# A change to a kernel

A Trainium2 kernel in raw Bass. Each change is traced through the code before it is run; then its result is given, and at the end why.

## The inputs

From the reference program:

~~~python
D_MODEL = 1024
BATCH = 1
SEQ = 256
DEPTH = 2
D_FF = 2816
DN_HEADS = 4
DN_HEAD_DIM = 128
DN_KEY_DIM = DN_HEADS * DN_HEAD_DIM
DN_VAL_DIM = DN_HEADS * DN_HEAD_DIM
DN_CONV = 4
DN_CHUNK = 64
CV_CHANNELS = 512
CV_KERNEL = 31
MLA_HEADS = 4
MLA_Q_LORA = 384
MLA_KV_LORA = 256
MLA_NOPE = 128
MLA_ROPE = 64
MLA_V = 128
ATTN_BLOCK = 128
ROPE_THETA = 10000.0
N_BRANCHES = 3
DEEPNORM_ALPHA = (2 * DEPTH) ** 0.25
DEEPNORM_BETA = (8 * DEPTH) ** -0.25
NORM_EPS = 1e-5
IN_SIZES = (DN_KEY_DIM, DN_KEY_DIM, DN_VAL_DIM, DN_VAL_DIM, DN_HEADS, DN_HEADS,
            2 * CV_CHANNELS, MLA_Q_LORA, MLA_KV_LORA, MLA_ROPE, N_BRANCHES * D_MODEL)
D_IN = sum(IN_SIZES)
N_MIXERS = 2
CONV_WIDTH = 3
ATTN_GROUPS = ((128, 1), (512, 4), (2048, 16))
N_GROUPS = len(ATTN_GROUPS)
HEADS_PER_GROUP = 5
HEAD_DIM = 64
ATTN_WIDTH = N_GROUPS * HEADS_PER_GROUP * HEAD_DIM
N_EXPERTS = 8
TOP_K = 2
D_FF_EXPERT = 2816
RMS_EPS = 1e-6
N_EVEN = (DEPTH + 1) // 2
N_ODD = DEPTH // 2
def setup_inputs(seed=0):
    out = dict(first_inputs(seed))
    for name, value in second_inputs(seed + 1).items():
        if name != "x":
            out[name + "_2"] = value
    return out
def setup_inputs(seed=0):
    import zlib
    import numpy as np
    out = dict(_drawn_inputs(seed))
    spreads = {}
    factors = {'b_gate': 8.0,
     'dn_a_log': 2.888,
     'dn_norm_w': 18.223,
     'cv_glu_b': 7.794,
     'cv_dw_b': 6.033,
     'cv_ln_g': 8.0,
     'cv_ln_b': 8.0,
     'cv_b_pw2': 4.579,
     'mla_q_norm_w': 8.0,
     'mla_kv_norm_w': 8.0}
    for name, (base, spread) in spreads.items():
        noise = np.random.default_rng([zlib.crc32(name.encode()), seed]).standard_normal(out[name].shape)
        drawn = base * np.exp(spread * noise) if base else spread * noise
        out[name] = jnp.asarray(drawn.astype(out[name].dtype))
    for name, factor in factors.items():
        out[name] = (out[name] * factor).astype(out[name].dtype)
    return out
~~~

## The kernel

This version passes the check below. Parts that the changes do not touch are left out, as marked.

~~~python
from contextlib import ExitStack
import numpy as np
import concourse.bass as bass
from concourse import mybir
F32 = mybir.dt.float32
F32R = mybir.dt.float32r
I32 = mybir.dt.int32
ALU = mybir.AluOpType
ACT = mybir.ActivationFunctionType
AX = mybir.AxisListType
P = 128
SEQ, D, DEPTH = 256, 1024, 2
TT = SEQ // P
KD = D // P
# ... lines 15 to 53 left out
    + [("z", [("w_in", 0, D, C_Z, 520)]),
       ("lora", [("w_in", 0, D, C_CQ, PANEL)]),
       ("lora", [("w_in", 0, D, C_CQ + PANEL, C_GATE - C_CQ - PANEL)])]
    + [("gate", [("w_in", 0, D, C_GATE + PANEL * i, PANEL)]) for i in range(GATE_PANELS)]
    + [("cv_out", [("cv_w_pw2", 0, CV, 0, D)]),
       ("dn_out", [("dn_w_o", 0, HEADS * HD, 0, D)]),
       ("mla_up", [("mla_w_uq", 0, QL, 0, HEADS * (NOPE + ROPE)), ("mla_w_ukv", 0, KVL, 0, HEADS * (NOPE + VD))]),
       ("mla_out", [("mla_w_o", 0, HEADS * VD, 0, D)]),
       ("out", [("w_out", 0, D // 2, 0, D)]),
       ("out", [("w_out", D // 2, D // 2, 0, D)])])
SECOND_PANELS = (
    [("conv_in", [("conv_w_in_2", 0, D, PANEL * i, PANEL)]) for i in range(6)]
    + [("conv_out", [("conv_w_out_2", 0, D // 2, 0, D)]), ("conv_out", [("conv_w_out_2", D // 2, D // 2, 0, D)])]
    + [("qk", [("attn_w_qkv_2", 0, D, PANEL * i, min(PANEL, 2 * AW - PANEL * i))]) for i in range(4)]
    + [("v", [("attn_w_qkv_2", 0, D, 2 * AW + 480 * i, 480)]) for i in range(2)]
    + [("attn_out", [("attn_w_o_2", 0, PANEL, 0, D)]),
       ("attn_out", [("attn_w_o_2", PANEL, 384, 0, D), ("attn_w_o_2", 896, 64, 0, D)])])
assert len(MIXER_PANELS) == MIX_USES
E_WIDTH, E_STEPS = 512, 6
E_LOADS = 3 * E_STEPS
E_START = (512, 0, 1024, 1536, 2048, 2560)
E_WORDS = KD * E_WIDTH
# ... lines 76 to 82 stand in the diff
def expert_cols(s):
    return min(E_WIDTH, FF - s * E_WIDTH)
def load_number(name):
    return 2 + E_ORDER.index(name)
def slot_loads(name):
    own = [m for m in E_ORDER if E_SLOT[m] == E_SLOT[name]]
    return len(own), own.index(name)
PANEL_WORDS = max(sum(-(-rows // P) * cols for _, rows, cols in [(m, r, c) for m, _, r, _, c in pieces])
                  for _, pieces in MIXER_PANELS + SECOND_PANELS)
def landed(use):
    return 16 * sum(len(MIXER_PANELS[u][1]) for u in range(use % 2, use + 1, 2))
LANDED_LAYER = [landed(MIX_USES - 2), landed(MIX_USES - 1)]
def landed_second(use):
    return DEPTH * LANDED_LAYER[use % 2] + 16 * sum(len(SECOND_PANELS[u][1]) for u in range(use % 2, use + 1, 2))
E_IN = [16 * E_AT] * 3 + [16 * 2 * DEPTH * MOD_UNITS] + [landed_second(len(SECOND_PANELS) - 2), landed_second(len(SECOND_PANELS) - 1)]
assert len(SECOND_PANELS) % 2 == 0
def build(nc, a, out):
    with ExitStack() as ctx:
        def sb(name, shape, dt=F32):
            return ctx.enter_context(nc.sbuf_tensor(name, shape, dt))
        def sem(name):
            return ctx.enter_context(nc.semaphore(name))
        def v3(tile, at, *dims):
            n = int(np.prod(dims))
            piece = tile[:, at:at + n]
            if len(dims) == 1:
                return piece
            names = "abcd"[:len(dims)]
            return piece.rearrange(f"p ({' '.join(names)}) -> p {' '.join(names)}", **dict(zip(names, dims)))
# ... lines 112 to 158 left out
        def parts(at, step, *dims):
            return [v3(ffn_arena, at + j * step, *dims) for j in range(2)]
# ... lines 161 to 163 left out
        slot_x_parts, slot_unit_parts = parts(18432, 1024, KD, P), parts(20480, 512, E_WIDTH // P, P)
# ... lines 165 to 167 left out
        def expert_tile(name, rest=False):
            dims = expert_shape(name)
            if name == "d5":
                return v3(mod_rest if rest else mod_sum, 1024, *dims)
            at = E_WORDS // 2 if name == "u5" else E_SLOT[name] * E_WORDS
# ... lines 173 to 281 left out
        gate_in, up_in, down_in, mod_in = sem("gate_in"), sem("up_in"), sem("down_in"), sem("mod_in")
        gate_done, up_done, down_done = sem("gate_done"), sem("up_done"), sem("down_done")
        gate_high, up_high, down_high = sem("gate_high"), sem("up_high"), sem("down_high")
# ... lines 285 to 290 left out
        panel_used = sem("panel_used")
# ... lines 292 to 332 left out
        expert_used, expert_hi, expert_lo = gate_done, gate_high, gate_low
        out_ready, stored = sem("out_ready"), sem("stored")
        def expert_done(i, name, before=False):
            return i * E_LOADS + load_number(name) + 1 - (E_LOADS if before else 0)
        block = ctx.enter_context(nc.Block())
        @block.sync
        def _(sp):
# ... lines 340 to 423 left out
            with sp.Fori(0, DEPTH) as l:
# ... lines 425 to 431 left out
                for use, (_, pieces) in enumerate(MIXER_PANELS):
# ... lines 433 to 437 left out
            for use, (name, pieces) in enumerate(SECOND_PANELS):
                panel_load(pieces, DEPTH * MIX_USES + use, use % 2)
                if name == "conv_out" and use == 7:
                    ffn_loads(by_k(a["ffn_w_gate_2"][0]), by_k(a["ffn_w_up_2"][0]), by_k(a["ffn_w_down_2"][0]), DEPTH * FFN_LAYER)
            first = [a[name][0, 0:1].rearrange("o (k p) n -> p (o k) n", p=P) for name in ("moe_w_gate_2", "moe_w_up_2")]
            c = slice(E_START[0], E_START[0] + E_WIDTH)
            sp.wait_ge(panel_used, 2 + DEPTH * MIX_USES + len(SECOND_PANELS))
            sp.dma_start(expert_tile("g0"), first[0][:, :, c]).then_inc(expert_in[E_SLOT["g0"]], 16)
            sp.wait_ge(grow_done, 4)
            sp.dma_start(expert_tile("u0"), first[1][:, :, c]).then_inc(expert_in[E_SLOT["u0"]], 16)
            sp.wait_ge(plan_ready, 1)
            last_item = sp.value_load(plan[0:1, ITEMS:ITEMS + 1], min_val=3, max_val=ITEMS - 2)
            def expert(i):
                e = sp.value_load(plan[0:1, i:i + 1] if isinstance(i, int) else plan[0:1, bass.ds(i, 1)], min_val=0, max_val=NE - 1)
                return [a[name][0, bass.ds(e, 1)].rearrange("o (k p) n -> p (o k) n", p=P)
                        for name in ("moe_w_gate_2", "moe_w_up_2", "moe_w_down_2")]
            def expert_fetch(i, name, sources):
                s = int(name[1])
                sp.wait_ge(expert_used, E_BASE + expert_done(i, E_AFTER[name], E_ORDER.index(E_AFTER[name]) >= E_ORDER.index(name)))
                source = sources["gud".index(name[0])]
                c = slice(E_START[s], E_START[s] + expert_cols(s))
                src = source[:, c.start // P:c.stop // P, :] if name[0] == "d" else source[:, :, c]
# ... lines 460 to 472 stand in the diff
            for t in range(TT):
                sp.wait_ge(out_ready, t + 1)
                sp.dma_start(out[0, t * P:(t + 1) * P, :], H[:, t, :]).then_inc(stored, 16)
            sp.wait_ge(stored, 16 * TT)
        @block.gpsimd
        def _(pool):
            def keep(tile, op, pattern, base, step, fill):
                pool.drain()
                nc.gpsimd.affine_select(out=tile, in_=tile, pattern=pattern, compare_op=op, fill=fill, base=base,
                                        channel_multiplier=step)
            nc.gpsimd.memset(ident[:], 0.0)
            keep(ident[:], ALU.not_equal, [[-1, P]], 0, 1, 1.0)
            pool.drain().then_inc(const_ready, 1)
            for tile, value in ((ones, 1.0), (causal, 0.0), (prefix, 1.0), (strict, 1.0), (same, 1.0), (in_chunk, 0.0), (level, 1.0)):
                nc.gpsimd.memset(tile[:], value)
            nc.gpsimd.memset(glu_pad[:, :, 0:32], 0.0)
            for j in range(HALF):
                nc.gpsimd.memset(small[:, 160 + j:161 + j], float(np.float32(10000.0) ** np.float32(-j / HALF)))
            keep(causal[:], ALU.is_ge, [[-1, P]], 0, 1, MASKED)
            keep(prefix[:], ALU.is_ge, [[1, P]], 0, -1, 0.0)
            keep(strict[:], ALU.is_ge, [[-1, P]], -1, 1, 0.0)
# ... lines 494 to 541 left out
        def ffn_in(bank, weights):
            for f in range(FB):
                for k in range(KD):
                    last = split_mm(banks[:, bank, f * SEQ:(f + 1) * SEQ], [w[:, k, f * P:(f + 1) * P] for w in weights],
# ... lines 546 to 572 left out
        def ffn_down(pe, n, s, first=False, final=False, units=unit_parts, weights=down_parts, width=SEQ):
            pe.wait_ge(down_low, n + s + 2)
            pe.wait_ge(act_ready, n + s + 1)
            for f in range(FB):
                for t in range(width // P):
                    last = down_block(units, weights, f, t, first and f == 0, final and f == FB - 1)
            last.then_inc(down_done, 1)
        def ffn_pe(pe, n, f):
            pe.wait_ge(x_low, f * 2 + 2)
            ffn_gate(pe, n, 0)
            ffn_up(pe, n, 0)
            ffn_gate(pe, n, 1)
            ffn_up(pe, n, 1)
            ffn_down(pe, n, 0, first=True)
            with pe.Fori(2, NS - 1) as s:
                ffn_gate(pe, n, s)
                ffn_up(pe, n, s)
                ffn_down(pe, n, s - 1)
            ffn_gate(pe, n, NS - 1)
            ffn_up(pe, n, NS - 1)
            ffn_down_last(pe, n)
        def gather_pe(pe, i):
            pe.wait_ge(pick_ready, i + 1)
            for b in range(KD):
                for t in range(TT):
                    last = mm(banks[:, 6 + b // 4, (b % 4) * P:(b % 4 + 1) * P], x_norm[:, t, b * P:(b + 1) * P], pick[:, t, :],
                              start=t == 0, stop=t == TT - 1)
            last.then_inc(gathered, 1)
        def expert_in_pe(pe, i, name, bank, before=False):
            pe.wait_ge(expert_lo, E_BASE + expert_done(i, name, before))
            w = expert_parts(name)
            cols = expert_cols(int(name[1]))
            for k in range(KD):
                last = split_mm(banks[:, bank, 0:cols], [v[:, k, :] for v in slot_x_parts], [v[:, k, :] for v in w], k == 0, k == KD - 1)
            last.then_inc(expert_used, 1)
        def expert_gate_pe(pe, i, s, step):
            pe.wait_ge(silu_done, step)
            expert_in_pe(pe, i, f"g{s}", 4)
        def expert_up_pe(pe, i, s, step):
            pe.wait_ge(unit_ready, step)
            expert_in_pe(pe, i, f"u{s}", 5)
        def expert_turn_pe(pe, s, step):
            pe.wait_ge(unit_ready, step + 2)
# ... lines 616 to 622 stand in the diff
            blocks = expert_cols(s) // P
            for c in range(2):
                for f in range(blocks):
                    last = split_mm(banks[:, c, :], [u[:, f, :] for u in slot_unit_parts], [v[:, f, c * 512:(c + 1) * 512] for v in w],
# ... lines 627 to 633 stand in the diff
            pe.wait_ge(weigh_ready, i + 1)
            pe.wait_ge(sum_done, i * 2 + 2)
            for t in range(TT):
                last = turn(banks[:, 2, t * P:(t + 1) * P], weigh[:, t, :])
            last.then_inc(weigh_turned, 1)
            expert_turn_pe(pe, 0, at)
            expert_up_pe(pe, i, 1, at + 2)
            expert_down_pe(pe, i, 0, at)
            for s in range(2, E_STEPS):
# ... lines 643 to 656 stand in the diff
                pe.wait_ge(x_ready, i + 2)
            for t in range(TT):
# ... lines 659 to 666 stand in the diff
        def mod_pe(pe, m, blocks=range(24)):
            pe.wait_ge(mod_summed, m + 1)
            for b in blocks:
                last = mm(banks[:, 0, b:b + 1], mod_sum[:, b * P:(b + 1) * P], ones[:, 0:1], start=True, stop=True)
            if blocks[-1] == 23:
                last.then_inc(mod_col_done, 1)
        def turn_h(pe, done, mod=None, fill=0):
            for t in range(TT):
                if t == 1 and mod is not None:
                    mod_pe(pe, mod, range(16))
                elif t == 1 and fill:
                    spin(5, fill)
                pe.wait_ge(norm_done, done + t + 1)
                for half in range(2):
                    for j in range(4):
                        b = 4 * half + j
                        last = turn(banks[:, (6, 4)[t] + half, j * P:(j + 1) * P], H[:, t, b * P:(b + 1) * P])
                    last.then_inc(turned, 1)
            if mod is not None:
                mod_pe(pe, mod, range(16, 24))
        act_fn = nc.scalar.activation
        def panel_high(act, n, s, landed_, done, tile, weights, high):
            act.wait_ge(landed_, (n + s) * 16 + 16)
            act.wait_ge(done, n + s + 1)
            for half in halves(tile):
                act_fn(weights[0][:, half, :], tile[:, half, :], ACT.Copy).then_inc(high, 1)
        def halves(tile):
            k = tile.shape[1] // 2
            return slice(0, k), slice(k, 2 * k)
        def gate_act(act, n, s):
            panel_high(act, n, s, gate_in, gate_done, gate_w, gate_parts, gate_high)
        def up_act(act, n, s):
            panel_high(act, n, s, up_in, up_done, up_w, up_parts, up_high)
        def down_act(act, n, s):
            panel_high(act, n, s, down_in, down_done, down_w, down_parts, down_high)
        def turned_tile(t):
            bank = (6, 4)[t]
            return banks[:, bank:bank + 2, :].rearrange("p h (j c) -> p (h j) c", j=4)
        def turned_act(act, before):
            for t in range(TT):
                act.wait_ge(turned, before + 2 * t + 2)
                act_fn(x_parts[0][:, :, t * P:(t + 1) * P], turned_tile(t), ACT.Copy).then_inc(x_high, 1)
        def x_high_act(act, x=x_parts, width=SEQ):
            act.drain()
            for half in halves(HT):
                act_fn(x[0][:, half, :], HT[:, half, 0:width], ACT.Copy).then_inc(x_high, 1)
        def silu_act(act, n, s, width):
            act.wait_ge(gate_done, n + s + 2)
            act.wait_ge(unit_ready, n + s + 1)
            act_fn(ffn_tmp[:, 0:width], banks[:, 4, 0:width], ACT.Silu).then_inc(silu_done, 1)
        def ffn_act(act, n):
            def step(s, final=False):
                silu_act(act, n, s, FB * SEQ)
                if final:
                    panel_high(act, n, s, down_in, gate_done, down_w, last_down_parts, down_high)
                else:
                    gate_act(act, n, s + 1)
                    up_act(act, n, s + 1)
                    down_act(act, n, s)
                act.wait_ge(unit_ready, n + s + 2)
                act_fn((last_unit_parts if final else unit_parts)[0], act_t, ACT.Copy).then_inc(unit_high, 1)
            up_act(act, n, 0)
# ... lines 729 to 742 stand in the diff
            act_fn(ffn_tmp[:, 0:width], banks[:, 4, 0:width], ACT.Silu).then_inc(silu_done, 1)
        def expert_unit_act(act, s, step):
            blocks = expert_cols(s) // P
            act.wait_ge(turned, E_TURNED + step + 1 - E_AT)
            act_fn(slot_unit_parts[0][:, 0:blocks, :], banks[:, 3, 0:blocks * P].rearrange("p (f c) -> p f c", f=blocks),
                   ACT.Copy).then_inc(unit_high, 1)
        def expert_act(act, i, weigh_act, gathered_act, slots_act, last=False):
            at = E_AT + i * E_STEPS
            expert_high_act(act, i, "u1")
            expert_high_act(act, i, "d0")
            weigh_act(i)
            for s in range(1, E_STEPS - 1):
                expert_silu_act(act, i, s, at + s, expert_cols(s))
                expert_unit_act(act, s - 1, at + s - 1)
                expert_high_act(act, i, f"g{s + 1}")
# ... lines 758 to 776 stand in the diff
        def std_act(act, m, eps):
            for t in range(TT):
                act.wait_ge(var_ready, m * TT - TT + t + 1)
                act_fn(spread[:, t, 0:1], moments[:, t, 1:2], ACT.Sqrt, bias=eps).then_inc(std_ready, 1)
        def ht_act(act, before):
            for i in range(4):
                t, half = i // 2, i % 2
                act.wait_ge(turned, before + i + 1)
                act_fn(HT[:, 4 * half:4 * half + 4, t * P:(t + 1) * P],
                       banks[:, (6, 4)[t] + half, :].rearrange("p (b c) -> p b c", b=4), ACT.Copy).then_inc(ht_ready, 1)
        tt, ts, stt = nc.vector.tensor_tensor, nc.vector.tensor_scalar, nc.vector.scalar_tensor_tensor
        def wide(ap, *dims):
            if len(dims) == 2:
                return ap.rearrange("p (a o) -> p a o", o=1).to_broadcast([P, *dims])
            return ap.rearrange("p (a b o) -> p a b o", b=dims[1], o=1).to_broadcast([P, *dims])
        def mod_vec(dve, m, j, cols):
            dve.wait_ge(mod_in, (m * MOD_UNITS + j) * 16 + 16)
            ts(mod_sum[:, cols], mod_w[:, 0, :], misc_col[:, 0:1], None, ALU.mult)
            for k in range(1, KD):
                dve.drain()
                stt(mod_sum[:, cols], mod_w[:, k, :], misc_col[:, k:k + 1], mod_sum[:, cols], ALU.mult, ALU.add)
            dve.drain().then_inc(mod_used, 1)
        def panel_low(dve, n, s, high, tile, weights, low):
            for i, half in enumerate(halves(tile)):
                dve.wait_ge(high, (n + s) * 2 + i + 1)
# ... lines 802 to 809 left out
        def x_low_vec(dve, f, x=x_parts, width=SEQ):
            for i, half in enumerate(halves(HT)):
# ... lines 812 to 822 left out
        def ffn_vec(dve, n, m=None):
            def step(s, final=False):
                if not final:
                    gate_vec(dve, n, s + 1)
                if m is not None and not final:
                    mod_vec(dve, m, s + 1, bass.ds(s * MOD_COLS + MOD_COLS, MOD_COLS))
                elif m is not None:
                    mod_vec(dve, m, NS, slice(NS * MOD_COLS, 3 * D))
                    dve.drain().then_inc(mod_summed, 1)
                dve.drain()
                if final:
                    panel_low(dve, n, s, down_high, down_w, last_down_parts, down_low)
                unit_vec(dve, n, s, FB * SEQ)
                if not final:
                    up_vec(dve, n, s + 1)
                    down_vec(dve, n, s)
                units = last_unit_parts if final else unit_parts
                dve.wait_ge(unit_high, n + s + 1)
                tt(units[1], act_t, units[0].bitcast(F32), ALU.subtract).then_inc(act_ready, 1)
            up_vec(dve, n, 0)
            if m is not None:
                mod_vec(dve, m, 0, slice(0, MOD_COLS))
# ... lines 845 to 856 stand in the diff
            tt(ffn_tmp[:, E_WIDTH:E_WIDTH + width], ffn_tmp[:, 0:width], banks[:, 5, 0:width], ALU.mult).then_inc(unit_ready, 1)
        def expert_rest_vec(dve, s, step):
            blocks = expert_cols(s) // P
            dve.wait_ge(unit_high, step + 1)
            tt(slot_unit_parts[1][:, 0:blocks, :], banks[:, 3, 0:blocks * P].rearrange("p (f c) -> p f c", f=blocks),
               slot_unit_parts[0][:, 0:blocks, :].bitcast(F32), ALU.subtract).then_inc(act_ready, 1)
        def expert_vec(dve, i, last=False):
            at = E_AT + i * E_STEPS
            expert_low_vec(dve, i, "u1")
            expert_low_vec(dve, i, "d0")
            for s in range(1, E_STEPS - 1):
                expert_rest_vec(dve, s - 1, at + s - 1)
                expert_low_vec(dve, i, f"g{s + 1}")
                expert_unit_vec(dve, i, s, at + s, expert_cols(s))
                expert_low_vec(dve, i, f"u{s + 1}")
# ... lines 872 to 882 stand in the diff
                expert_low_vec(dve, i + 1, "g1")
                expert_unit_vec(dve, i, 0, at + E_STEPS, E_WIDTH)
        def layer_norm(dve, m, scale, whole):
            for t in range(TT):
                if t == 0:
                    dve.wait_ge(tile_done, m)
                else:
                    dve.wait_ge(*whole)
                stt(H[:, t, :], H[:, t, :], scale, acc[:, t, :], ALU.mult, ALU.add)
                dve.drain()
                for half in range(2):
                    nc.vector.bn_stats(stats[:, t, half, :], H[:, t, half * 512:(half + 1) * 512])
                dve.drain()
                nc.vector.bn_aggr(moments[:, t, :], stats[:, t, :, :])
                dve.drain().then_inc(var_ready, 1)
                dve.wait_ge(norm_in, m * 32)
                stt(H[:, t, :], H[:, t, :], moments[:, t, 0:1], row_g[:], ALU.subtract, ALU.mult)
                dve.wait_ge(std_ready, m * TT - TT + t + 1)
                nc.vector.reciprocal(spread[:, t, 1:2], spread[:, t, 0:1])
                dve.drain()
                stt(H[:, t, :], H[:, t, :], spread[:, t, 1:2], row_b[:], ALU.mult, ALU.add).then_inc(norm_done, 1)
        def mixer_pe(pe, l):
# ... lines 905 to 911 left out
            def project(tile, c, bank, half):
                for k in range(KD):
                    last = mm(bank[:, half * SEQ:(half + 1) * SEQ], tile[:, k, c:c + P], HT[:, k, :], start=k == 0, stop=k == KD - 1)
                return last
            def projection(use, first_pair):
                tile = v3(panel_ready(use), 0, KD, PANEL)
                for j in range(2):
                    bank = pair_bank(first_pair + j)
                    for half in range(2):
                        last = project(tile, (2 * j + half) * P, bank, half)
# ... lines 922 to 1100 left out
            for b in range(QB + KVB):
                bank = (0, 0, 1, 2, 2)[b]
                at = (0, SEQ, 0, 0, SEQ)[b]
                for t in range(TT):
                    last = turn(banks[:, bank, at + t * P:at + (t + 1) * P], lora[:, t, b * P:(b + 1) * P])
# ... lines 1106 to 1182 left out
        def mixer_act(act, l):
            def copy(out, src):
                return act_fn(out, src, ACT.Copy)
# ... lines 1186 to 1306 left out
            for b in range(QB + KVB):
                bank, at = (0, 0, 1, 2, 2)[b], (0, SEQ, 0, 0, SEQ)[b]
                dst = cqT[:, b, :] if b < QB else ckvT[:, b - QB, :]
                last = act_fn(dst, banks[:, bank, at:at + SEQ], ACT.Identity, scale=pcol[:, ROW_QN + b:ROW_QN + b + 1], bias=0.0)
# ... lines 1311 to 1323 left out
            for h in range(HEADS):
                for i, tile in enumerate((first_s, second_s)):
# ... lines 1326 to 1587 left out
        def _(pe):
# ... lines 1589 to 1721 left out
                                  start=k == 0, stop=k == KD - 1)
                if t == 0:
                    last.then_inc(tile_done, 1)
            pe.drain().then_inc(mix_done, 1)
            pe.drain().then_inc(panel_used, 2)
            norm_pe(3)
            for t in range(TT):
                for k in range(KD):
                    last = mm(banks[:, 6, t * NE:(t + 1) * NE], HT[:, k, t * P:(t + 1) * P], router[:, k, :], start=k == 0, stop=k == KD - 1)
            last.then_inc(route_done, 1)
            spin(5, 3)
            pe.wait_ge(chosen_ready, 1)
            for t in range(TT):
                mm(banks[:, 7, t * NE:(t + 1) * NE], prefix[:], chosen[:, t, :], start=True, stop=t == 0)
                if t:
                    mm(banks[:, 7, t * NE:(t + 1) * NE], ones[:], chosen[:, 0, :], start=False, stop=True)
            for t in range(TT):
                mm(banks[:, 7, 16:16 + NE], ones[:], chosen[:, t, :], start=t == 0, stop=t == TT - 1)
            mm(banks[:, 6, 0:P], ones[:], prefix[:], start=True, stop=True).then_inc(counted, 1)
            spin(5, 10)
            pe.wait_ge(plan_ready, 1)
            last_item = pe.value_load(plan[0:1, ITEMS:ITEMS + 1], min_val=3, max_val=ITEMS - 2)
            gather_pe(pe, 0)
            pe.wait_ge(x_low, FFNS * 2 + 2)
            expert_gate_pe(pe, -1, 0, E_AT + 1)
            expert_up_pe(pe, -1, 0, E_AT + 1)
            with pe.Fori(0, last_item) as i:
                expert_pe(pe, i)
            expert_pe(pe, last_item, True)
        @block.scalar
        def _(act):
            act.drain().then_inc(silu_done, 1)
            act.wait_ge(setup_turned, 1)
            act_fn(mod_bias[:], banks[:, 3, 0:P], ACT.Copy)
            act_fn(misc_col[:, 0:8], banks[:, 3, P:P + 8], ACT.Silu)
            act_fn(misc_col[:, 8:32], banks[:, 3, P + 8:P + 32], ACT.Copy)
            act_fn(small[:, 320:324], banks[:, 3, 160:164], ACT.Copy).then_inc(col_ready, 1)
            with act.Fori(0, DEPTH) as l:
                n = l * FFN_LAYER
                gate_act(act, n, 0)
                turned_act(act, l * 12)
                ffn_act(act, n)
                std_act(act, l * LN_LAYER + 1, 4 * LN_EPS)
                ht_act(act, l * 12 + 4)
                mod_act(act, l * 2)
                mixer_act(act, l)
                std_act(act, l * LN_LAYER + 2, LN_EPS)
                gate_act(act, n + NS, 0)
                turned_act(act, l * 12 + 8)
                ffn_act(act, n + NS)
                std_act(act, l * LN_LAYER + 3, 4 * LN_EPS)
# ... lines 1773 to 1779 left out
            def norm_act(j, high=False):
                rms_act(j)
                for q in range(4):
# ... lines 1783 to 1788 left out
                    if high and q % 2:
                        half = halves(HT)[q // 2]
                        act.drain()
                        act_fn(x_parts[0][:, half, :], HT[:, half, :], ACT.Copy).then_inc(x_high, 1)
                act.wait_ge(grow_done, j + 1)
                for i in range(2):
                    last = act_fn(gate_row[:, i * 512:(i + 1) * 512], banks[:, i, :], ACT.Copy)
                last.then_inc(grow_ready, 1)
            norm_act(0)
            for i in range(8):
                act.wait_ge(pair_done, PAIRS + i + 1)
                dst = b_conv if i < 4 else c_conv
                act_fn(dst[:, 2 * (i % 4):2 * (i % 4) + 2, :], banks[:, 4 + i % 4, :].rearrange("p (a b) -> p a b", a=2), ACT.Copy).then_inc(pair_taken, 1)
# ... lines 1802 to 1806 left out
            for i in range(12):
# ... lines 1808 to 1811 left out
                act_fn(dst, banks[:, 4 + i % 4, 0:cols], ACT.Copy).then_inc(pair_taken, 1)
            def blocks_act(dst, bank, q):
                if q < 3:
                    return act_fn(dst[:, 2 * q:2 * q + 2, :], banks[:, bank, :].rearrange("p (a b) -> p a b", a=2), ACT.Copy)
                act_fn(dst[:, 6, :], banks[:, bank, 0:SEQ], ACT.Copy)
                return act_fn(dst[0:AW % P, 7, :], banks[0:AW % P, bank, SEQ:], ACT.Copy)
            for q in range(8):
                act.wait_ge(a_turned, q + 1)
                blocks_act(a_qT if q < 4 else a_kT, q, q % 4).then_inc(a_qk_ready, 1)
            act.wait_ge(a_max, 1)
            act_fn(a_up, a_up, ACT.Exp)
            for h in range(AH):
                for t in range(TT):
                    i = t * AH + h
                    s = a_s[:, h, 0:P] if t == 0 else a_s[:, h, P:]
                    act_fn(s, s, ACT.Exp, scale=A_SCALE, bias=a_neg[:, i:i + 1], accum_out=a_sum[:, i:i + 1])
                act.drain().then_inc(a_exp, 1)
            for q in range(4):
                act.wait_ge(a_oT_done, q + 1)
                blocks_act(a_oT, 4 + q, q).then_inc(a_oT_ready, 1)
            norm_act(3)
            act.wait_ge(route_exp, 1)
            act_fn(r_exp, r_exp, ACT.Exp).then_inc(route_exp, 1)
            def gathered_act(i):
                act.wait_ge(gathered, i + 1)
                for b in range(KD):
# ... lines 1838 to 1844 stand in the diff
                act.wait_ge(expert_used, E_BASE + expert_done(i, "d5"))
                act_fn(slot_out[:, 512:D], banks[:, 1, :], ACT.Copy).then_inc(slots_taken, 1)
            def weigh_act(i):
                act.wait_ge(weigh_turned, i + 1)
                act_fn(weighT.rearrange("p t c -> p (t c)"), banks[:, 2, 0:SEQ], ACT.Copy).then_inc(weigh_taken, 1)
            expert_high_act(act, -1, "g0")
            expert_high_act(act, -1, "u0")
# ... lines 1852 to 1857 stand in the diff
                expert_act(act, i, weigh_act, gathered_act, slots_act)
            expert_act(act, last_item, weigh_act, gathered_act, slots_act, True)
            rms_act(4)
        @block.vector
        def _(dve):
            for s in (gate_low, up_low, down_low, unit_ready, mod_used):
                dve.drain().then_inc(s, 1)
            dve.wait_ge(setup_in, 16)
            dve.drain().then_inc(norm_done, TT)
            dve.wait_ge(setup_row, 112)
            nc.vector.tensor_copy(small[0:2 * TT, 192:192 + P], small[0:2 * TT, 0:P].bitcast(I32)).then_inc(pos_ready, 1)
            dve.wait_ge(const_ready, 1)
            dve.wait_ge(col_ready, 1)
            with dve.Fori(0, DEPTH) as l:
                n = l * FFN_LAYER
                gate_vec(dve, n, 0)
                turned_vec(dve, l * 2)
                ffn_vec(dve, n, l * 2)
                layer_norm(dve, l * LN_LAYER + 1, 2 * ALPHA, (down_done, n + NS + 1))
                mixer_vec(dve, l)
                layer_norm(dve, l * LN_LAYER + 2, ALPHA, (mix_done, l + 1))
# ... lines 1879 to 1994 left out
            for t in range(TT):
                for i, heads in enumerate((8, AH - 8)):
# ... lines 1997 to 2029 left out
            expert_low_vec(dve, -1, "g0")
# ... lines 2031 to 2074 left out
            dve.drain().then_inc(plan_ready, 1)
            ts(item_expert, item_expert, 1.0, None, ALU.add)
            dve.drain()
            tt(item_hot, by_item(item_expert), by_expert(count_up[:, 0:NE]), ALU.is_equal)
            dve.drain()
            pick_expert(item_pass, first_item)
            tt(item_pass, count_up[:, 0:ITEMS], item_pass, ALU.subtract)
            dve.drain()
            ts(item_pass, item_pass, -1.0, -float(P), ALU.add, ALU.mult)
            for t in range(TT):
                pick_expert(item_slot[:, t, :], token_rank[:, t, :])
                tt(item_slot[:, t, :], item_slot[:, t, :], item_pass, ALU.add)
                pick_expert(item_gate[:, t, :], route[:, t * NE:(t + 1) * NE])
            def weigh_vec(i):
                for t in range(TT):
                    last = ts(weigh[:, t, :], count_up, mod_sum[:, bass.ds(256 + t * ITEMS + i, 1)], mod_sum[:, bass.ds(288 + t * ITEMS + i, 1)],
                              ALU.is_equal, ALU.mult)
                last.then_inc(weigh_ready, 1)
            def pick_vec(i):
                for t in range(TT):
                    last = ts(pick[:, t, :], count_up, mod_sum[:, bass.ds(256 + t * ITEMS + i, 1)], None, ALU.is_equal)
                last.then_inc(pick_ready, 1)
            dve.drain().then_inc(sum_done, 2)
            last_item = dve.value_load(plan[0:1, ITEMS:ITEMS + 1], min_val=3, max_val=ITEMS - 2)
            pick_vec(0)
            expert_low_vec(dve, -1, "u0")
            x_low_vec(dve, FFNS, slot_x_parts, P)
            weigh_vec(0)
            pick_vec(1)
            expert_low_vec(dve, 0, "g1")
            expert_unit_vec(dve, -1, 0, E_AT, E_WIDTH)
            def sum_vec(i):
                for t in range(TT):
                    dve.wait_ge(scattered, i * 2 + t + 1)
                    b = (2, 6)[t]
                    tt(experts_sum[:, t, :], experts_sum[:, t, :], banks[:, b:b + 2, :].rearrange("p b c -> p (b c)"), ALU.add).then_inc(sum_done, 1)
            with dve.Fori(0, last_item) as i:
                expert_vec(dve, i)
                sum_vec(i)
                weigh_vec(i + 1)
                pick_vec(i + 2)
                dve.drain()
            expert_vec(dve, last_item, True)
            sum_vec(last_item)
            dve.drain()
            residual(3, experts_sum)
            dve.wait_ge(norm_in, NORMS * 32 + 16)
            for t in range(TT):
                dve.wait_ge(std_ready, (NORMS + 4) * TT + t + 1)
                nc.vector.reciprocal(spread[:, t, 1:2], spread[:, t, 0:1])
                dve.drain()
# ... lines 2126 to 2147 left out
~~~

## The check

Each version is built for the chip and then run in the instruction-level simulator with its race detector on. The run must end, and the outputs must be finite and agree with the reference within bounds. A version can fail by a data race, a semaphore race, a deadlock, NaN or inf, wrong values, a read of memory that it has not written, or a refusal by the build. The simulator fills memory that was never written with NaN and refuses most reads of bytes that still belong to an earlier tile.

## Change 1, to the kernel above

~~~diff
--- before.py
+++ after.py
@@ -76,7 +76,7 @@
 E_AT = (2 * DEPTH + 1) * NS
 E_BASE = E_AT + 1
 E_TURNED = 4 * (DEPTH * 3 + 4)
-E_ORDER = ["g1", "u1", "d0", "g2", "u2", "d1", "g3", "u3", "d2", "g4", "u4", "d3", "g5", "u5", "d4", "d5", "g0", "u0"]
+E_ORDER = ["g1", "u1", "d0", "g2", "u2", "d1", "g3", "u3", "d2", "g4", "u4", "d3", "g5", "u5", "d4", "g0", "d5", "u0"]
 E_SLOT = dict(g1=0, u1=1, d0=2, g2=3, u2=0, d1=1, g3=2, u3=3, d2=0, g4=1, u4=2, d3=3, g5=0, u5=4, d4=1, d5=5, g0=2, u0=3)
 E_AFTER = dict(g1="u5", u1="d4", d0="g0", g2="u0", u2="g1", d1="u1", g3="d0", u3="g2", d2="u2", g4="d1", u4="g3", d3="u3",
                g5="d2", u5="d2", d4="g4", d5="d5", g0="u4", u0="d3")
@@ -460,13 +460,14 @@
                 sp.dma_start(expert_tile(name), src).then_inc(expert_in[E_SLOT[name]], 16)
             with sp.Fori(0, last_item) as i:
                 sources = expert(i)
-                for name in E_ORDER[:16]:
+                for name in E_ORDER[:15]:
                     expert_fetch(i, name, sources)
-                sources = expert(i + 1)
-                for name in E_ORDER[16:]:
-                    expert_fetch(i, name, sources)
+                following = expert(i + 1)
+                expert_fetch(i, "g0", following)
+                expert_fetch(i, "d5", sources)
+                expert_fetch(i, "u0", following)
             sources = expert(last_item)
-            for name in E_ORDER[:16]:
+            for name in E_ORDER[:15] + ["d5"]:
                 expert_fetch(last_item, name, sources)
             sp.wait_ge(norm_done, (DEPTH * LN_LAYER + 1) * TT)
             sp.dma_start(row_b[:], row(a["final_g_2"].rearrange("(o d) -> o d", o=1))).then_inc(norm_in, 16)
@@ -616,7 +617,7 @@
             for f in range(expert_cols(s) // P):
                 last = turn(banks[:, 3, f * P:(f + 1) * P], ffn_tmp[:, E_WIDTH + f * P:E_WIDTH + (f + 1) * P])
             last.then_inc(turned, 1)
-        def expert_down_pe(pe, i, s, step):
+        def expert_down_pe(pe, i, s, step, loads=1):
             pe.wait_ge(expert_lo, E_BASE + expert_done(i, f"d{s}"))
             pe.wait_ge(act_ready, step + 1)
             w = expert_parts(f"d{s}")
@@ -627,7 +628,7 @@
                                     s == 0 and f == 0, s == E_STEPS - 1 and f == blocks - 1)
                 if s == E_STEPS - 1 and c == 0:
                     last.then_inc(down_done, 1)
-            last.then_inc(expert_used, 1)
+            last.then_inc(expert_used, loads)
         def expert_pe(pe, i, final=False):
             at = E_AT + i * E_STEPS
             expert_gate_pe(pe, i, 1, at + 2)
@@ -643,14 +644,16 @@
                 expert_gate_pe(pe, i, s, at + s + 1)
                 expert_turn_pe(pe, s - 1, at + s - 1)
                 expert_up_pe(pe, i, s, at + s + 1)
-                if s == E_STEPS - 1 and not final:
+                if s == E_STEPS - 2 and not final:
                     gather_pe(pe, i + 1)
                 expert_down_pe(pe, i, s - 1, at + s - 1)
             expert_turn_pe(pe, E_STEPS - 1, at + E_STEPS - 1)
-            expert_down_pe(pe, i, E_STEPS - 1, at + E_STEPS - 1)
             if not final:
                 pe.wait_ge(x_low, (i + 1 + FFNS) * 2 + 2)
                 expert_gate_pe(pe, i, 0, at + E_STEPS + 1)
+            expert_down_pe(pe, i, E_STEPS - 1, at + E_STEPS - 1, 2 if final else 1)
+            if not final:
+                expert_up_pe(pe, i, 0, at + E_STEPS + 1)
             pe.wait_ge(slots_taken, i + 1)
             pe.wait_ge(weigh_taken, i + 1)
             if not final:
@@ -659,8 +662,6 @@
                 for c in range(2):
                     last = mm(banks[:, (2, 6)[t] + c, :], weighT[:, t, :], slot_out[:, c * 512:(c + 1) * 512], start=True, stop=True)
                 last.then_inc(scattered, 1)
-            if not final:
-                expert_up_pe(pe, i, 0, at + E_STEPS + 1)
         def spin(bank, n):
             for _ in range(n):
                 mm(banks[:, bank, :], ident[:], level[:, 0:4, :].rearrange("p i c -> p (i c)"), start=True, stop=True)
@@ -729,14 +730,14 @@
             with act.Fori(0, NS - 1) as s:
                 step(s)
             step(NS - 1, True)
-        def expert_high_act(act, i, name):
+        def expert_high_act(act, i, name, skipped=0):
             loads, own = slot_loads(name)
             extra = 1 if E_SLOT[name] in (E_SLOT["g0"], E_SLOT["u0"]) else 0
             act.wait_ge(expert_in[E_SLOT[name]], E_IN[E_SLOT[name]] + (i * loads + own + extra) * 16 + 16)
             act.wait_ge(expert_used, E_BASE + expert_done(i, name) - 3)
             tile, high = expert_tile(name), expert_high(name)
-            for half in halves(tile):
-                act_fn(high[:, half, :], tile[:, half, :], ACT.Copy).then_inc(expert_hi, 1)
+            for h, half in enumerate(halves(tile)):
+                act_fn(high[:, half, :], tile[:, half, :], ACT.Copy).then_inc(expert_hi, 1 if h else 1 + skipped)
         def expert_silu_act(act, i, s, step, width):
             act.wait_ge(expert_used, E_BASE + expert_done(i, f"g{s}"))
             act.wait_ge(unit_ready, step + 1)
@@ -758,19 +759,22 @@
                 expert_high_act(act, i, f"u{s + 1}")
                 expert_high_act(act, i, f"d{s}")
             final = E_STEPS - 1
+            if not last:
+                gathered_act(i + 1)
             expert_silu_act(act, i, final, at + final, expert_cols(final))
             expert_unit_act(act, final - 1, at + final - 1)
-            expert_high_act(act, i, f"d{final}")
             if not last:
                 expert_high_act(act, i, "g0")
-                gathered_act(i + 1)
+                act.wait_ge(expert_used, E_BASE + expert_done(i, f"u{final}"))
+                x_high_act(act, slot_x_parts, P)
+            expert_high_act(act, i, f"d{final}", 2 if last else 0)
             expert_unit_act(act, final, at + final)
             if not last:
                 expert_high_act(act, i, "u0")
+                expert_silu_act(act, i, 0, at + E_STEPS, E_WIDTH)
             slots_act(i)
             if not last:
                 expert_high_act(act, i + 1, "g1")
-                expert_silu_act(act, i, 0, at + E_STEPS, E_WIDTH)
         def mod_act(act, m):
             act.wait_ge(mod_col_done, m + 1)
             act_fn(mod_col[:, bass.ds(m * 24, 24)], banks[:, 0, 0:24], ACT.Copy)
@@ -845,12 +849,12 @@
             with dve.Fori(0, NS - 1) as s:
                 step(s)
             step(NS - 1, True)
-        def expert_low_vec(dve, i, name):
+        def expert_low_vec(dve, i, name, loads=1):
             tile, rest, high = expert_tile(name), expert_tile(name, True), expert_high(name)
             for h, half in enumerate(halves(tile)):
                 dve.wait_ge(expert_hi, (E_AT + expert_done(i, name)) * 2 - 1 + h)
                 last = tt(rest[:, half, :], tile[:, half, :], high[:, half, :].bitcast(F32), ALU.subtract)
-            last.then_inc(expert_lo, 1)
+            last.then_inc(expert_lo, loads)
         def expert_unit_vec(dve, i, s, step, width):
             dve.wait_ge(silu_done, step + 2)
             dve.wait_ge(expert_used, E_BASE + expert_done(i, f"u{s}"))
@@ -872,11 +876,12 @@
                 expert_low_vec(dve, i, f"d{s}")
             final = E_STEPS - 1
             expert_rest_vec(dve, final - 1, at + final - 1)
-            expert_low_vec(dve, i, f"d{final}")
+            if not last:
+                expert_low_vec(dve, i, "g0")
             expert_unit_vec(dve, i, final, at + final, expert_cols(final))
             if not last:
-                expert_low_vec(dve, i, "g0")
                 x_low_vec(dve, i + FFNS + 1, slot_x_parts, P)
+            expert_low_vec(dve, i, f"d{final}", 2 if last else 1)
             expert_rest_vec(dve, final, at + final)
             if not last:
                 expert_low_vec(dve, i, "u0")
@@ -1838,7 +1843,6 @@
                     last = act_fn(HT[:, b, 0:P], banks[:, 6 + b // 4, (b % 4) * P:(b % 4 + 1) * P], ACT.Identity,
                                   scale=mod_scale[:, b:b + 1], bias=mod_col[:, 72 + b:73 + b])
                 last.then_inc(x_ready, 1)
-                x_high_act(act, slot_x_parts, P)
             def slots_act(i):
                 act.wait_ge(down_done, i + FFNS * NS + 2)
                 act_fn(slot_out[:, 0:512], banks[:, 0, :], ACT.Copy)
@@ -1852,6 +1856,7 @@
             act.wait_ge(plan_ready, 1)
             last_item = act.value_load(plan[0:1, ITEMS:ITEMS + 1], min_val=3, max_val=ITEMS - 2)
             gathered_act(0)
+            x_high_act(act, slot_x_parts, P)
             expert_high_act(act, 0, "g1")
             expert_silu_act(act, -1, 0, E_AT, E_WIDTH)
             with act.Fori(0, last_item) as i:
~~~

### Trace

1. Hunks, in order.
 - E_ORDER: d5 and g0 swap. Index 15 is g0, 16 is d5, 17 is u0. This feeds `load_number`, `slot_loads` and `expert_done`.
 - sync: the fetch order per expert becomes g0, d5, u0. The last expert fetches the first 15 names, then d5.
 - `expert_down_pe`: gains `loads`, added to expert_used.
 - `expert_pe`: the gather moves to s == 4. Next g0 goes before d5 and u0 after it (banks 4, 5, 0, 1), ahead of the scatter.
 - `expert_high_act`: gains `skipped` on expert_hi.
 - `expert_act`: gathered_act, g0 high, x high, d5, u0 and silu are reordered.
 - `expert_low_vec`: gains `loads` on expert_lo.
 - `expert_vec`: g0 low, then the x low part, then d5.
 - `gathered_act`: loses its `x_high_act`, which moves to the callers.

2. Numbers. `expert_done(i, name)` is i*18 + load_number + 1 = 18i + index + 3. For i = 0: g1 3, u1 4, d0 5, up to d4 17, g0 18, d5 19, u0 20. For i = 1, g1 is 21. Old numbers for i = 0 were d5 18, g0 19, u0 20. In a middle trip i = 1, the queues issue g5 33, u5 34, d4 35, g0 36, d5 37, u0 38, then g1 39. ACT, DVE and PE all follow that order, so the loop numbering is consistent.

3. The last trip skips g0. d5 is numbered 18L+19 while only 18L+17 loads precede it. expert_hi needs (E_AT+18L+19)*2-1 for the first half. ACT has given 2(E_AT+18L+17) and adds 1+2, making 2(E_AT+18L+17)+3, which equals 2(E_AT+18L+19)-1. The second half adds 1. expert_lo adds 2 and reaches E_BASE+18L+19, and the PE adds 2 to expert_used, so `slots_act`'s wait on d5 is met. ACT's own wait for d5 is E_BASE+18L+16, reached once g5, u5 and earlier are done. The last expert's skipped number is thus handled.

4. Does the first, half-sized trip i = -1 get the same care? It contains only g0 and u0. New numbers: g0 is -18+18 = 0 and u0 is -18+20 = 2. Old numbers were 1 and 2. The missing d5 now sits between them at 1, and g0 has moved to 0.

5. What do the semaphores hold when the experts begin? `silu_act` waits gate_done at n+s+2, and `panel_high` waits at n+s+1. The FFN thus starts from 1 and ends at E_AT+1 = E_BASE. expert_used is gate_done. expert_lo is gate_low, which DVE's `for s in (gate_low, ...)` starts at 1, so it also stands at E_BASE. gate_high gets two per load and stands at 2*E_AT. The constants agree: u0 of i = -1 needs E_BASE+2 after two loads, and g1 of expert 0 needs expert_hi 2E_AT+5 after four increments.

6. `expert_low_vec(dve, -1, "g0")` waits expert_hi at (E_AT+0)*2-1 = 2E_AT-1, then 2E_AT. Both are true before ACT's first expert copy. DVE then reads `tile` and `high` for g0, while ACT writes `high` in `expert_high_act(act, -1, "g0")` and adds only afterwards. The DMA landing was covered only through that ACT wait. Lines just ahead of the DVE call are left out, so some other ordering there cannot be excluded. The printed wait itself orders nothing. The old target 2E_AT+1 did.

7. `expert_gate_pe(pe, -1, 0, E_AT + 1)` waits expert_lo at E_BASE+0, already true. Does the PE read g0's rest too early? It first waits `x_low` at FFNS*2+2. DVE produces that after the low parts of g0 and u0, so the PE side is largely covered by the neighbouring wait.

8. The reader of the gate's bank: `expert_silu_act(act, -1, 0, E_AT, E_WIDTH)` waits `expert_used` at E_BASE + expert_done(-1, "g0") = E_BASE, and unit_ready at E_AT+1. unit_ready began at 1 and gained one per FFN step, so it is E_AT+1 already. ACT then reads `banks[:, 4, 0:width]`. The PE writes that bank in `expert_in_pe(pe, -1, "g0", 4)` and signals E_BASE+1 only after its last matmul. Is there another order? ACT runs gathered_act(0), x_high_act, `expert_high_act(act, 0, "g1")`, then the silu. The g1 copy waits expert_used at E_BASE+3-3 = E_BASE and the landing of g1. Neither comes from the gate matmuls.

9. Timing of that pair. The PE starts after x_low, which follows ACT's x_high. It then runs eight `split_mm` of 512 columns into bank 4. ACT meanwhile copies g1, 4096 elements per partition at 0.833 ns, and goes to the silu with nothing holding it. Whichever is quicker, no semaphore edge runs from the last gate matmul to the silu's read. The Trainium skill's PSUM page says TensorE writing a bank × quadrant while ScalarE reads it collides and is not arbitrated by the hardware. Even without overlap in time, this is an unordered write and read of the same PSUM bytes.

10. Further users of the number 0. sync fetches d0 for i = 0 with E_AFTER g0, "before": expert_done(0,"g0",True) = 0, so it waits E_BASE where the target was E_BASE+1. d0 shares slot 2 with g0. Whether the PE reads the slot tile itself depends on `expert_parts`, which is left out. DVE's g0 low read is issued ahead of plan_ready, which sync awaits, so that reader is earlier. g1's fetch wait is E_BASE-2, as before.

11. Remaining edits. Slot counters: slot 2 holds d0, g3, u4, g0 and slot 3 holds g2, u3, d3, u0, in unchanged order. For i = -1, g0 waits (-4+3+1)*16+16 = 16 past its base, which is right. d5 is alone in slot 5. sync's g0 fetch waits for u4, and d5 for the previous d5 (18i+1), both already reachable.

12. Does the moved work deadlock? The gather at s == 4 needs pick_ready i+2, given by `pick_vec` in the trip before (pick_vec(1) ahead of i = 0). ACT's new wait for u5 precedes x high, and the PE reaches u5 without needing the new x. The PE's g0 needs x_low, from x high, and d5's PE work comes after. u0 needs unit_ready at+E_STEPS+1, which DVE gives for unit 5 before it. Silu of the next g0 on ACT precedes slots_act. It needs g0's matmuls and unit_ready at+7, both available. No cycle appears.

13. Weighing. The loop and last expert balance, and totals balance too, so no hang is expected. The fault is the opening load: g0 of i = -1 is number 0, so the waits on expert_hi, expert_lo and expert_used for it are already met. The DVE read of g0's high part is met first, with left-out lines before it. The silu read of bank 4 against the PE's gate matmuls is unordered in printed code on every schedule. The forecast is a data race reported at the first expert's start. Wrong values would be only a later symptom.

Verdict before the run: it fails with a data race (chance of passing: 3 in 100).

### Result

The version failed with a data race.

~~~text
RaceCondition: Single-core race (core 0)
READ(expert_raw_51) without proper synchronization with prior op WRITE(expert_raw_51) that updates down_in to 896, but this READ only waited on down_in >= 880. The prior op is SDMA packets on HWDGE queue of SP (qSPDynamicHW) engines 0,1,2,3,4,5,6,7,8,9,10,11,12,13,14,15 (#318 on engine 0).
Prior Instruction I-560 :  SP DMACopy wait:S[panel_used]>=58 out=[dt.float32@expert_raw_51_set+8192:[[16384, 128], [512, 8], [1, 512]]] in=[dt.float32@in_moe_w_gate_2_dram_set+512:[[2816, 128], [360448, 8], [1, 512]]] queue=qSPDynamicHW mode=Copy oob_is_err=True cce_op=AluOpType.bypass single_packet=False ant_dge_precooked=True  update:S[down_in]+=16
Current Instruction I-8694 : DVE TensorTensor wait:S[gate_high]>=109 out=[dt.float32r@expert_rest_52_set+8192:[[16384, 128], [1, 2048]]] in=[dt.float32@expert_raw_51_set+8192:[[16384, 128], [1, 2048]], dt.float32@ffn_arena_49_set+14336:[[21552, 128], [1, 2048]]] op=AluOpType.subtract 
~~~

## Trying a fix

Step 6 found it: with E_AT = 55, gate_high>=109 is its already met target 2E_AT-1 for g0, so nothing covers I-560's down_in 896. Steps 8 and 10 name the same slip on expert_used. The opening trip must count its missing d5, as the last counts g0.

~~~diff
--- before.py
+++ after.py
@@ -334,5 +334,5 @@
         out_ready, stored = sem("out_ready"), sem("stored")
         def expert_done(i, name, before=False):
-            return i * E_LOADS + load_number(name) + 1 - (E_LOADS if before else 0)
+            return i * E_LOADS + load_number(name) + 2 - (E_LOADS if before else 0)
         block = ctx.enter_context(nc.Block())
         @block.sync
@@ -600,5 +600,5 @@
                               start=t == 0, stop=t == TT - 1)
             last.then_inc(gathered, 1)
-        def expert_in_pe(pe, i, name, bank, before=False):
+        def expert_in_pe(pe, i, name, bank, before=False, loads=1):
             pe.wait_ge(expert_lo, E_BASE + expert_done(i, name, before))
             w = expert_parts(name)
@@ -606,11 +606,11 @@
             for k in range(KD):
                 last = split_mm(banks[:, bank, 0:cols], [v[:, k, :] for v in slot_x_parts], [v[:, k, :] for v in w], k == 0, k == KD - 1)
-            last.then_inc(expert_used, 1)
+            last.then_inc(expert_used, loads)
         def expert_gate_pe(pe, i, s, step):
             pe.wait_ge(silu_done, step)
             expert_in_pe(pe, i, f"g{s}", 4)
-        def expert_up_pe(pe, i, s, step):
+        def expert_up_pe(pe, i, s, step, loads=1):
             pe.wait_ge(unit_ready, step)
-            expert_in_pe(pe, i, f"u{s}", 5)
+            expert_in_pe(pe, i, f"u{s}", 5, loads=loads)
         def expert_turn_pe(pe, s, step):
             pe.wait_ge(unit_ready, step + 2)
@@ -1750,5 +1750,5 @@
             pe.wait_ge(x_low, FFNS * 2 + 2)
             expert_gate_pe(pe, -1, 0, E_AT + 1)
-            expert_up_pe(pe, -1, 0, E_AT + 1)
+            expert_up_pe(pe, -1, 0, E_AT + 1, 2)
             with pe.Fori(0, last_item) as i:
                 expert_pe(pe, i)
@@ -1853,5 +1853,5 @@
                 act_fn(weighT.rearrange("p t c -> p (t c)"), banks[:, 2, 0:SEQ], ACT.Copy).then_inc(weigh_taken, 1)
             expert_high_act(act, -1, "g0")
-            expert_high_act(act, -1, "u0")
+            expert_high_act(act, -1, "u0", 2)
             act.wait_ge(plan_ready, 1)
             last_item = act.value_load(plan[0:1, ITEMS:ITEMS + 1], min_val=3, max_val=ITEMS - 2)
@@ -2103,5 +2103,5 @@
             last_item = dve.value_load(plan[0:1, ITEMS:ITEMS + 1], min_val=3, max_val=ITEMS - 2)
             pick_vec(0)
-            expert_low_vec(dve, -1, "u0")
+            expert_low_vec(dve, -1, "u0", 2)
             x_low_vec(dve, FFNS, slot_x_parts, P)
             weigh_vec(0)
~~~

Opening g0 becomes number 1, d5 the skipped 2, u0 number 3, next g1 number 4. DVE waits for gate_high 111 and 112 on g0, then 115 and 116 on u0, which ACT's extra 2 supplies. The silu, the d0 fetch and the g1 high copy now wait for g0's matmuls. Later trips keep their relative counts. The risk is a left-out line that uses these counts directly, or a second fault in the moved work; no cycle shows in the printed code. Chance of passing: 85 in 100.

The patched version passed the check.

The pass confirms that numbering the opening `g0` as 1 and paying the missing `d5` at `u0` closes the reported race, and that the three counters still balance through the last trip. It is a cure: the lost order returns and every reordering of the change stays. The `expert_used` side, the silu and the `d0` fetch, was not tested alone, and the patched version was not run on a chip.

## Why change 1 failed

The deciding rule is that a wait whose count earlier increments already complete orders nothing that comes after those increments. Before the change the opening `g0` had number 1, so DVE's first target was 2E_AT+1, reachable only after ACT's first half, and ACT had itself waited for the full landing. A chip is exposed too, since the Trainium skill's DMA page says only the full increment of 16 shows that the data landed.

The trace in hindsight. Steps 4 and 6 decided it, and both hold. Step 6 left open whether omitted lines before the DVE call ordered the read; the message settles that they did not. Step 13 speaks of the high part, whereas the reported pair is the raw tile and its DMA, which step 6 had covered as well. The silu's read of bank 4 (step 8) was never reported by a run; by the code the patched version lacks that fault, since the wait's target becomes E_BASE+1.

To carry over. When loads numbered by position in a list are reordered, recompute the wait targets of a partial opening trip as well as the last: a load whose number drops to the count already reached waits for nothing.
